# A change to a kernel

A Trainium2 kernel in Tile for eight cores. Each change is traced through the code before it is run; then its result is given, and at the end why.

## The inputs

From the reference program:

~~~python
D_MODEL = 1024
BATCH = 1
SEQ = 512
DEPTH = 1
CHUNK = 64
CONV_WIDTH = D_MODEL // 2
CONV_GROUPS = 8
CONV_K = 3
ATTN_HEADS = 8
HEAD_DIM = 64
ATTN_WIDTH = ATTN_HEADS * HEAD_DIM
N_BRANCH = 2
Q_BLOCK = 128
FFN_HIDDEN = 2816
FFN_CONV_K = 3
EPS = 1e-6
IN_SPLITS = (CONV_WIDTH, CONV_WIDTH, CONV_WIDTH, ATTN_WIDTH, ATTN_WIDTH, ATTN_WIDTH, ATTN_HEADS, N_BRANCH * D_MODEL)
IN_WIDTH = sum(IN_SPLITS)
kernel_name = "hybrid_gated_conv_fox_convffn"
_drawn_inputs = setup_float32
def setup_float32(seed: int = 0) -> dict:
    key = jax.random.key(0)
    ks = jax.random.split(key, 16)
    f32 = jnp.float32
    L = DEPTH
    x = jax.random.normal(ks[0], (BATCH, SEQ, D_MODEL), f32)
    norm_mix_g = 1.0 + 0.02 * jax.random.normal(ks[1], (L, D_MODEL), f32)
    w_in = jax.random.normal(ks[2], (L, D_MODEL, IN_WIDTH), f32) * D_MODEL ** -0.5
    b_f = 2.0 + 0.5 * jax.random.normal(ks[3], (L, ATTN_HEADS), f32)
    b_gate = 0.02 * jax.random.normal(ks[4], (L, N_BRANCH * D_MODEL), f32)
    conv_mix_w = jax.random.normal(ks[5], (L, CONV_K, CONV_WIDTH), f32) * CONV_K ** -0.5
    w_out_conv = jax.random.normal(ks[6], (L, CONV_WIDTH, D_MODEL), f32) * CONV_WIDTH ** -0.5
    w_out_attn = jax.random.normal(ks[7], (L, ATTN_WIDTH, D_MODEL), f32) * ATTN_WIDTH ** -0.5
    w_o = jax.random.normal(ks[8], (L, D_MODEL, D_MODEL), f32) * D_MODEL ** -0.5
    norm_ffn_g = 1.0 + 0.02 * jax.random.normal(ks[9], (L, D_MODEL), f32)
    w_up = jax.random.normal(ks[10], (L, D_MODEL, 2 * FFN_HIDDEN), f32) * D_MODEL ** -0.5
    conv_ffn_w = jax.random.normal(ks[11], (L, FFN_CONV_K, 2 * FFN_HIDDEN), f32) * FFN_CONV_K ** -0.5
    w_down = jax.random.normal(ks[12], (L, FFN_HIDDEN, D_MODEL), f32) * FFN_HIDDEN ** -0.5
    norm_f_g = 1.0 + 0.02 * jax.random.normal(ks[13], (D_MODEL,), f32)
    return {"x": x, "norm_mix_g": norm_mix_g, "w_in": w_in, "b_f": b_f, "b_gate": b_gate,
            "conv_mix_w": conv_mix_w, "w_out_conv": w_out_conv, "w_out_attn": w_out_attn,
            "w_o": w_o, "norm_ffn_g": norm_ffn_g, "w_up": w_up, "conv_ffn_w": conv_ffn_w,
            "w_down": w_down, "norm_f_g": norm_f_g}
def setup_float32(seed=0):
    import zlib
    import numpy as np
    out = dict(_drawn_inputs(seed))
    spreads = {}
    factors = {'norm_mix_g': 2.673, 'b_gate': 8.0, 'norm_ffn_g': 11.562, 'norm_f_g': 7.506}
    for name, (base, spread) in spreads.items():
        noise = np.random.default_rng([zlib.crc32(name.encode()), seed]).standard_normal(out[name].shape)
        drawn = base * np.exp(spread * noise) if base else spread * noise
        out[name] = __import__('jax').numpy.asarray(drawn.astype(out[name].dtype))
    for name, factor in factors.items():
        out[name] = (out[name] * factor).astype(out[name].dtype)
    return out
def setup_inputs():
    return {k: jnp.asarray(v).astype(jnp.bfloat16) for k, v in setup_float32(0).items()}
~~~

## The kernel

This version passes the check below.

~~~python
from concourse import mybir
import concourse.bass as bass
BF = mybir.dt.bfloat16
F32 = mybir.dt.float32
A = mybir.AluOpType
AF = mybir.ActivationFunctionType
AX = mybir.AxisListType
ET = mybir.EngineType
RG = [list(range(8))]
EIGHT = ("core_a", "core_b", "hbm")
EPS = 1e-6
NEG = -1e30
FOUR = ("core_a", "core_b")
def input_shard_spec():
    return {
        "b_f": (None, EIGHT),
        "conv_mix_w": (None, None, EIGHT),
        "w_out_conv": (None, None, EIGHT),
        "w_out_attn": (None, None, EIGHT),
        "w_o": (None, None, FOUR),
        "w_down": (None, None, FOUR),
        "norm_f_g": (FOUR,),
        "norm_ffn_g": (None, FOUR),
    }
def kernel(tc, ins, outs):
    nc = tc.nc
    ts, ds = bass.ts, bass.ds
    with (
        tc.sbuf_pool(name="sb", bufs=1) as sb,
        tc.psum_pool(name="ps", bufs=1) as ps,
        tc.manual_schedule(engines={ET.PE, ET.DVE, ET.Activation, ET.Pool, ET.SP}),
    ):
        def st(shape, dt=BF, name=None, tag=None):
            return sb.tile(shape, dt, name=name, tag=tag or name)
        def bank(b, name, shape=(128, 512), dt=F32):
            return ps.tile(list(shape), dt, name=name, tag=f"bank{b}")
        def after(ins_, *earlier):
            for e in earlier:
                tc.add_manual_dep(ins_.ins, e.ins.name, mybir.DependencyInfo(
                    mybir.DependencyClass.Sync, mybir.DependencyReason.DATA), reason="prefetch order")
        x, out = ins["x"][0], outs[0][0]
        win = ins["w_in"][0].rearrange("(k p) c -> p k c", p=128)
        xt = st([128, 4, 1024], name="xt")
        g8 = st([8, 128], name="g8")
        nc.sync.dma_start(out=xt[:, 0, :], in_=x[ts(0, 128), :])
        nc.scalar.dma_start(out=g8[:], in_=ins["norm_mix_g"][0].rearrange("(k p) -> k p", p=128))
        for i in range(1, 4):
            nc.sync.dma_start(out=xt[:, i, :], in_=x[ts(i, 128), :])
        pid = nc.sync.partition_id()
        pidg = nc.gpsimd.partition_id()
        pidv = nc.vector.partition_id()
        wq = st([128, 8, 193], name="wq")
        wc = st([128, 8, 192], name="wc")
        sm = st([16, 128], name="sm")
        cw = st([6, 352], name="cw")
        bf_ = st([128, 1], name="bf_")
        dmy = st([128, 2], F32, name="dmy")
        ident = st([128, 128], name="ident")
        nhalf = st([128, 4], F32, name="nhalf")
        epst = st([128, 1], F32, name="epst")
        wrm = st([128, 512], name="wrm")
        nc.vector.memset(wrm[:], 0.0)
        nc.gpsimd.memset(dmy[:], 0.0)
        nc.gpsimd.memset(epst[:], EPS)
        nc.gpsimd.memset(nhalf[:], -0.5)
        nc.gpsimd.memset(ident[:], 1.0)
        nc.gpsimd.affine_select(ident[:], ident[:], pattern=[[-1, 128]], compare_op=A.is_equal,
                                fill=0.0, base=0, channel_multiplier=1)
        nc.scalar.activation(dmy[:, 1:2], dmy[:, 0:1], AF.Softplus)
        nc.gpsimd.dma_start(out=wq[:, :, 192:193], in_=win[:, :, ds(pidg + 3072, 1)])
        nc.gpsimd.dma_start(out=bf_[:], in_=ins["b_f"][0:1, :].to_broadcast([128, 1]))
        for j in (2, 0, 1):
            nc.sync.dma_start(out=wq[:, :, ts(j, 64)], in_=win[:, :, ds(pid * 64 + 512 * (j + 3), 64)])
        for j in (1, 0, 2):
            nc.sync.dma_start(out=wc[:, :, ts(j, 64)], in_=win[:, :, ds(pid * 64 + 512 * j, 64)])
        wg = st([128, 8, 2, 128], name="wg")
        for j in (1, 0):
            nc.sync.dma_start(out=wg[:, :, j, :], in_=win[:, :, ds(pid * 128 + 3080 + 1024 * j, 128)])
        wz = st([128, 8, 128], name="wz")
        nc.sync.dma_start(out=wz[64:128], in_=ins["w_out_attn"][0].rearrange("(r p) d -> p r d", p=64))
        nc.sync.dma_start(out=wz[0:64], in_=ins["w_out_conv"][0].rearrange("(r p) d -> p r d", p=64))
        chain = []
        def pf(out_, in_, depth=3, deps=()):
            d = nc.sync.dma_start(out=out_, in_=in_)
            if len(chain) >= depth:
                after(d, chain[-depth])
            after(d, *deps)
            chain.append(d)
            return d
        nt = (128, 128, 96)
        wo = st([128, 8, 256], name="wo")
        wov = ins["w_o"][0].rearrange("(r p) d -> p r d", p=128)
        gfin = st([128, 256], name="gfin")
        wu = st([128, 8, 2, 352], name="wu")
        wuv = ins["w_up"][0].rearrange("(k p) (j c) -> p k j c", p=128, j=2)
        wd = st([128, 8, 3, 256], name="wd")
        wdv = ins["w_down"][0].rearrange("(r q) d -> q r d", r=8)
        for r in range(0, 8, 4):
            pf(wo[:, r : r + 4, :], wov[:, r : r + 4, :])
        for j in range(2):
            for k in range(0, 8, 2):
                pf(wu[:, k : k + 2, j, :], wuv[:, k : k + 2, j, ds(pid * 352, 352)])
        pf(gfin[:], ins["norm_f_g"][:].unsqueeze(0).to_broadcast([128, 256]))
        for s in range(3):
            for r in range(0, 8, 4):
                pf(wd[0 : nt[s], r : r + 4, s, :], wdv[s * 128 : s * 128 + nt[s], r : r + 4, :])
        H = range(2)
        hc = [ts(h, 256) for h in H]
        zo = st([128, 8, 512], name="zo")
        mr = [st([128, 8, 128], name=f"mr{h}") for h in H]
        hr = [st([128, 2, 8, 128], name=f"hr{h}") for h in H]
        s1r = [st([128, 8], F32, name=f"s1r{h}") for h in H]
        gr = [[st([128, 8, 128], name=f"gr{h}{s}") for s in range(3)] for h in H]
        fin = [st([128, 8, 256], name=f"fin{h}") for h in H]
        s2r = [st([128, 8], F32, name=f"s2r{h}") for h in H]
        shared = [zo[:]] + [b[h][:] for b in (mr, hr, s1r, fin, s2r) for h in H] + [g[:] for p in gr for g in p]
        with tc.collective(replica_groups=RG, shared_outs=shared, sems=24) as cc:
            sem_it = iter(cc.sems)
            def send(dst, src, **kw):
                s = next(sem_it)
                inc = cc.remote_dma_broadcast_einops(dst, src, remote_sem=s, **kw)
                cc.wait_inc(s, inc, acquire=[dst])
            def warm(n, b, cols=512):
                w = bank(b, f"warm{b}_{nc.next_id()}")
                for _ in range(n):
                    nc.tensor.matmul(w[:, 0:cols], lhsT=wrm[:, 0:128], rhs=wrm[:, 0:cols], start=True, stop=True)
            hT = st([128, 8, 512], name="hT")
            ss = st([128, 12], F32, name="ss")
            smc = st([128, 28], F32, name="smc")
            gmix, gffn, bgt, wmx = smc[:, 0:8], smc[:, 8:10], smc[:, 10:12], smc[:, 12:15]
            xn = [st([128, 1024], name=f"xn{i}") for i in range(4)]
            def square(i):
                sq = st([128, 1024], name=f"sq{i}", tag=f"sq{i % 2}")
                if i % 2 == 1:
                    nc.scalar.activation(sq[:], xt[:, i, :], AF.Square, scale=1 / 32, accum_out=ss[:, i : i + 1])
                    nc.scalar.activation(ss[:, 4 + i : 5 + i], ss[:, i : i + 1], AF.Identity, bias=epst[:])
                else:
                    nc.vector.scalar_tensor_tensor(sq[:], xt[:, i, :], 1 / 1024, xt[:, i, :], op0=A.mult,
                                                   op1=A.mult, accum_out=ss[:, i : i + 1])
                    nc.vector.tensor_scalar_add(ss[:, 4 + i : 5 + i], ss[:, i : i + 1], EPS)
            def rstd(i):
                nc.gpsimd.tensor_tensor(ss[:, 8 + i : 9 + i], ss[:, 4 + i : 5 + i], nhalf[:, 0:1], op=A.pow)
            def norm(i):
                nc.vector.tensor_scalar_mul(xn[i][:], xt[:, i, :], ss[:, 8 + i : 9 + i])
            ptx = [[bank(2 * h + q, f"ptx{h}{q}", (128, 4, 256), BF) for q in range(2)] for h in H]
            def flip(i):
                for k in range(8):
                    nc.tensor.transpose(ptx[i // 2][k // 4][:, k % 4, ts(i % 2, 128)], xn[i][:, ts(k, 128)], ident[:])
            def hevac(h, k, act):
                o, i, g = hT[:, k, hc[h]], ptx[h][k // 4][:, k % 4, :], gmix[:, k : k + 1]
                if act:
                    nc.scalar.activation(o, i, AF.Copy, scale=g)
                else:
                    nc.vector.tensor_scalar_mul(o, i, g)
            warm(10, 7)
            square(0)
            square(1)
            square(2)
            square(3)
            for i in range(4):
                rstd(i)
            smp = bank(6, "smp", (128, 64), BF)
            nc.tensor.transpose(smp[:, 0:8], g8[:], ident[0:8, 0:8])
            nc.vector.tensor_copy(gmix, smp[:, 0:8])
            norm(0)
            norm(1)
            flip(0)
            warm(2, 7)
            flip(1)
            norm(2)
            hevac(0, 0, False)
            hevac(0, 4, True)
            hevac(0, 1, False)
            hevac(0, 5, True)
            flip(2)
            norm(3)
            hevac(0, 2, False)
            hevac(0, 6, True)
            hevac(0, 3, False)
            hevac(0, 7, True)
            warm(2, 7)
            flip(3)
            for k in range(4):
                hevac(1, k, False)
                hevac(1, 4 + k, True)
            tri = st([128, 128], F32, name="tri")
            nc.gpsimd.memset(tri[:], 1.0)
            nc.gpsimd.affine_select(tri[:], tri[:], pattern=[[1, 128]], compare_op=A.is_ge,
                                    fill=0.0, base=0, channel_multiplier=-1)
            ones = st([128, 128], F32, name="ones")
            nc.gpsimd.memset(ones[:], 1.0)
            neg = st([128, 128], name="neg")
            nc.gpsimd.memset(neg[:], 0.0)
            nc.gpsimd.affine_select(neg[:], neg[:], pattern=[[-1, 128]], compare_op=A.is_ge,
                                    fill=NEG, base=0, channel_multiplier=1)
            sel = st([8, 4, 128], name="sel")
            nc.gpsimd.memset(sel[:], 0.0)
            for j in range(2):
                nc.gpsimd.affine_select(sel[:], sel[:], pattern=[[-1, 4], [0, 128]], compare_op=A.not_equal,
                                        fill=1.0, base=-4 * j, channel_multiplier=1)
            nc.gpsimd.memset(sm[:], 0.0)
            pp = st([128, 514], name="pp")
            nc.gpsimd.memset(pp[:, 0:2], 0.0)
            onesb = st([128, 128], name="onesb")
            nc.gpsimd.memset(onesb[:], 1.0)
            us = [st([128, 2, 514], name=f"us{s}") for s in range(3)]
            for s in range(3):
                nc.gpsimd.memset(us[s][:, :, 0:2], 0.0)
            nc.gpsimd.dma_start(out=sm[0:2, :], in_=ins["norm_ffn_g"][0].rearrange("(k p) -> k p", p=128))
            nc.gpsimd.dma_start(out=sm[2:4, :],
                                in_=ins["b_gate"][0].rearrange("(j c) -> j c", j=2)[:, ds(pidg * 128, 128)])
            nc.gpsimd.dma_start(out=sm[4:7, 64:128], in_=ins["conv_mix_w"][0])
            for t in range(3):
                nc.gpsimd.dma_start(
                    out=cw[2 * t : 2 * t + 2, :],
                    in_=ins["conv_ffn_w"][0, t].rearrange("(h c) -> h c", h=2)[:, ds(pidg * 352, 352)])
            pvf = bank(4, "pvf", (128, 4, 65))
            for i in range(4):
                for k in range(8):
                    nc.tensor.matmul(pvf[:, i, :], lhsT=hT[:, k, ts(i, 128)], rhs=wq[:, k, 128:193],
                                     start=k == 0, stop=k == 7)
            nb = st([128, 1], F32, name="nb")
            nc.vector.tensor_scalar_mul(nb[:], bf_[:], -1.0)
            sp = st([128, 4], F32, name="sp")
            nc.scalar.activation(sp[:], pvf[:, :, 64], AF.Softplus, scale=-1.0, bias=nb[:])
            nc.scalar.activation(dmy[:, 1:2], dmy[:, 0:1], AF.Exp)
            v = st([128, 4, 64], name="v")
            nc.vector.tensor_copy(v[:], pvf[:, :, 0:64])
            pqk = bank(5, "pqk")
            def accum(dst, lhs, h, ks=range(8)):
                for k in ks:
                    nc.tensor.matmul(dst, lhsT=lhs(k), rhs=hT[:, k, hc[h]], start=k == 0, stop=k == 7)
            qT, kT = st([64, 512], name="qT"), st([64, 512], name="kT")
            accum(pqk[:, hc[0]], lambda k: wq[:, k, 0:128], 0)
            nc.vector.tensor_copy(kT[:, hc[0]], pqk[64:128, hc[0]])
            nc.vector.tensor_scalar_mul(qT[:, hc[0]], pqk[0:64, hc[0]], 0.125)
            pC = bank(6, "pC", (128, 4))
            nc.tensor.matmul(pC[:], lhsT=tri[:], rhs=sp[:], start=True, stop=False)
            for b in range(3):
                nc.tensor.matmul(pC[:, b + 1 : 4], lhsT=ones[:], rhs=sp[:, b : b + 1].to_broadcast([128, 3 - b]),
                                 start=False, stop=b == 2)
            c2 = st([128, 2, 4], name="c2")
            nc.vector.tensor_copy(c2[:, 0, :], pC[:])
            nc.vector.tensor_sub(c2[:, 1, :], pC[:], c2[:, 0, :])
            accum(pqk[:, hc[1]], lambda k: wq[:, k, 0:128], 1)
            pct = bank(7, "pct", (8, 128), BF)
            nc.tensor.transpose(pct[:], c2[:].rearrange("p a b -> p (a b)"), ident[:])
            cT = st([8, 128], name="cT")
            nc.vector.tensor_copy(cT[:], pct[:])
            nc.scalar.activation(qT[:, hc[1]], pqk[0:64, hc[1]], AF.Copy, scale=0.125)
            nc.vector.tensor_copy(kT[:, hc[1]], pqk[64:128, hc[1]])
            P, PT = [None] * 4, [None] * 4
            sts = [st([128, 3], F32, name=f"sts{i}") for i in range(4)]
            pc1 = bank(0, "pc1")
            pci = bank(1, "pci")
            S01 = bank(2, "S01")
            S = [S01[:, 0:128], S01[:, 128:384], None, None]
            pT012 = bank(6, "pT012", (128, 8, 128), BF)
            pT = [pT012[:, 0:1], pT012[:, 1:3], pT012[:, 3:6], None]
            pou = bank(5, "pou")
            zs = st([128, 512], name="zs")
            def scores(i):
                for b in range(i + 1):
                    nc.tensor.matmul(S[i][:, ts(b, 128)], lhsT=sel[:, b, :], rhs=cT[:], start=True, stop=False)
                    nc.tensor.matmul(S[i][:, ts(b, 128)], lhsT=qT[:, ts(i, 128)], rhs=kT[:, ts(b, 128)],
                                     start=False, stop=b < i)
                nc.tensor.matmul(S[i][:, ts(i, 128)], lhsT=ident[:], rhs=neg[:], start=False, stop=True)
            def smax(i):
                nc.vector.tensor_reduce(sts[i][:, 0:1], S[i], axis=AX.X, op=A.max, negate=True)
            def expo(i):
                P[i] = st([128, (i + 1) * 128], name=f"P{i}")
                nc.scalar.activation(P[i][:], S[i], AF.Exp, bias=sts[i][:, 0:1], accum_out=sts[i][:, 1:2])
            def pnorm(i):
                nc.vector.reciprocal(sts[i][:, 2:3], sts[i][:, 1:2])
                nc.vector.tensor_scalar_mul(P[i][:], P[i][:], sts[i][:, 2:3])
            def pflip(i):
                if i == 3:
                    pT[3] = bank(7, "pT3", (128, 4, 128), BF)[:]
                for b in range(i + 1):
                    nc.tensor.transpose(pT[i][:, b, :], P[i][:, ts(b, 128)], ident[:])
            def pevac(i, act=False):
                PT[i] = st([128, i + 1, 128], name=f"PT{i}")
                (nc.scalar.copy if act else nc.vector.tensor_copy)(PT[i][:], pT[i])
            def pv(i):
                for b in range(i + 1):
                    nc.tensor.matmul(pou[64:128, ts(i, 128)], lhsT=v[:, b, :], rhs=PT[i][:, b, :],
                                     start=b == 0, stop=b == i)
            def osend(h):
                nc.scalar.copy(zs[64:128, hc[h]], pou[64:128, hc[h]])
                send(zo[64:128, :, hc[h]], zs[64:128, hc[h]], repeat="R p f -> S p R f")
            def conv_in(h):
                accum(pc1[:, hc[h]], lambda k: wc[:, k, 0:128], h)
                accum(pci[64:128, hc[h]], lambda k: wc[:, k, 128:192], h)
            ccs = st([128, 512], name="ccs")
            def conv_mul(h):
                nc.scalar.copy(ccs[64:128, hc[h]], pc1[64:128, hc[h]])
                nc.vector.tensor_mul(pp[64:128, 2 + h * 256 : 258 + h * 256], pci[64:128, hc[h]], ccs[64:128, hc[h]])
            def conv_pe(h):
                for t in range(3):
                    nc.tensor.matmul(pou[0:64, hc[h]], lhsT=dgm[64:128, t, :],
                                     rhs=pp[64:128, t + h * 256 : t + h * 256 + 256], start=t == 0, stop=t == 2)
            cbs = st([64, 512], name="cbs")
            def zsend(h):
                nc.vector.tensor_mul(zs[0:64, hc[h]], pou[0:64, hc[h]], cbs[:, hc[h]])
                send(zo[0:64, :, hc[h]], zs[0:64, hc[h]], repeat="R p f -> S p R f")
            tg = [st([128, 512], name=f"tg{j}") for j in range(2)]
            pg = {}
            def gate(j, h):
                if j not in pg:
                    pg[j] = bank((3, 2)[j], f"pg{j}")
                accum(pg[j][:, hc[h]], lambda k: wg[:, k, j, :], h)
            def gate_act(j, h):
                nc.scalar.activation(tg[j][:, hc[h]], pg[j][:, hc[h]], AF.Tanh, scale=0.5, bias=hb[:, j : j + 1])
            scores(0)
            scores(1)
            smax(0)
            expo(0)
            S[2] = bank(3, "S2", (128, 384))[:]
            S[3] = bank(4, "S3")[:]
            smax(1)
            scores(2)
            scores(3)
            expo(1)
            accum(pc1[:, hc[0]], lambda k: wc[:, k, 0:128], 0)
            smax(2)
            nc.scalar.copy(ccs[64:128, hc[0]], pc1[64:128, hc[0]])
            pnorm(0)
            expo(2)
            pflip(0)
            accum(pci[64:128, hc[0]], lambda k: wc[:, k, 128:192], 0)
            pnorm(1)
            smax(3)
            pevac(0, True)
            pflip(1)
            expo(3)
            smp2 = bank(7, "smp2", (128, 64), BF)
            nc.tensor.transpose(smp2[:, 0:7], sm[0:7, :], ident[0:7, 0:7])
            pevac(1)
            nc.vector.tensor_copy(smc[:, 8:15], smp2[:, 0:7])
            pv(0)
            pv(1)
            osend(0)
            pnorm(2)
            pflip(2)
            hb = st([128, 2], F32, name="hb")
            nc.vector.tensor_scalar_mul(hb[:], bgt, 0.5)
            dgm = st([128, 3, 64], name="dgm")
            for t in range(3):
                nc.vector.tensor_scalar_mul(dgm[64:128, t, :], ident[64:128, 64:128], wmx[64:128, t : t + 1])
            accum(pc1[:, hc[1]], lambda k: wc[:, k, 0:128], 1)
            nc.scalar.copy(ccs[64:128, hc[1]], pc1[64:128, hc[1]])
            nc.scalar.copy(cbs[:, hc[0]], pc1[0:64, hc[0]])
            nc.vector.tensor_mul(pp[64:128, 2:258], pci[64:128, hc[0]], ccs[64:128, hc[0]])
            pevac(2)
            pnorm(3)
            conv_pe(0)
            pflip(3)
            pv(2)
            nc.vector.tensor_mul(zs[0:64, hc[0]], pou[0:64, hc[0]], cbs[:, hc[0]])
            send(zo[0:64, :, hc[0]], zs[0:64, hc[0]], repeat="R p f -> S p R f")
            accum(pci[64:128, hc[1]], lambda k: wc[:, k, 128:192], 1)
            pevac(3)
            pv(3)
            osend(1)
            nc.scalar.copy(cbs[:, hc[1]], pc1[0:64, hc[1]])
            nc.vector.tensor_mul(pp[64:128, 258:514], pci[64:128, hc[1]], ccs[64:128, hc[1]])
            gate(1, 0)
            conv_pe(1)
            nc.vector.tensor_mul(zs[0:64, hc[1]], pou[0:64, hc[1]], cbs[:, hc[1]])
            send(zo[0:64, :, hc[1]], zs[0:64, hc[1]], repeat="R p f -> S p R f")
            gate(0, 0)
            gate_act(1, 0)
            gate_act(0, 0)
            pa = bank(4, "pa")
            py = bank(7, "py")
            m1 = st([128, 2, 256], F32, name="m1")
            m2 = st([128, 2, 256], F32, name="m2")
            ms = [st([128, 4, 2, 128], name=f"ms{h}") for h in H]
            def y(h):
                for r in range(8):
                    nc.tensor.matmul(py[:, hc[h]], lhsT=wz[0:64, r, :], rhs=zo[0:64, r, hc[h]],
                                     start=r == 0, stop=r == 7)
                    nc.tensor.matmul(pa[:, hc[h]], lhsT=wz[64:128, r, :], rhs=zo[64:128, r, hc[h]],
                                     start=r == 0, stop=r == 7)
                nc.vector.scalar_tensor_tensor(m1[:, h], tg[0][:, hc[h]], 1.0, py[:, hc[h]], op0=A.add, op1=A.mult)
                nc.vector.scalar_tensor_tensor(m2[:, h], tg[1][:, hc[h]], 1.0, pa[:, hc[h]], op0=A.add, op1=A.mult)
                m0 = ms[h][:].rearrange("p d b t -> p d (b t)")
                nc.vector.tensor_add(m0[:, 0], m1[:, h], m2[:, h])
                nc.vector.tensor_copy(m0[:, 1:4], m0[:, 0:1].to_broadcast([128, 3, 256]))
                send(mr[h][:], ms[h][:].rearrange("p d b t -> p (d b) t"), rearrange="R p S t -> S p R t")
            px = bank(0, "px")
            pth = bank(1, "pth", (128, 4, 128), BF)
            xob = st([128, 2, 256], name="xob")
            x1b = st([128, 2, 256], name="x1b")
            x1 = st([128, 2, 256], F32, name="x1")
            hs = st([128, 2, 2, 128], name="hs")
            junk = st([128, 256], name="junk")
            s1 = st([128, 2], F32, name="s1")
            xflat = xt[:].rearrange("p i d -> p (i d)")
            gffb = gffn.unsqueeze(2).to_broadcast([128, 2, 128])
            def x1_pe(h):
                for r in range(8):
                    nc.tensor.matmul(px[:, hc[h]], lhsT=mr[h][:, r, :], rhs=wo[:, r, :], start=r == 0, stop=r == 7)
            def x1_out(h):
                nc.vector.scalar_tensor_tensor(x1b[:, h], px[:, hc[h]], 0.5, xob[:, h], op0=A.mult, op1=A.add)
                for j in range(2):
                    nc.tensor.transpose(pth[:, 2 * h + j, :], x1b[:, h, ts(j, 128)], ident[:])
                nc.vector.tensor_tensor(hs[:, h], pth[:, 2 * h : 2 * h + 2, :], gffb, op=A.mult)
                for j in range(2):
                    send(hr[h][:, j], hs[:, h, j, :], repeat="R p t -> S p R t")
                nc.vector.scalar_tensor_tensor(x1[:, h], px[:, hc[h]], 0.5, xob[:, h], op0=A.mult, op1=A.add)
                nc.scalar.activation(junk[:], x1[:, h], AF.Square, scale=1 / 32, accum_out=s1[:, h : h + 1])
                send(s1r[h][:], s1[:, h : h + 1], repeat="R p f -> S p (R f)")
            rt = st([128, 2, 6], F32, name="rt")
            rh = st([128, 2, 4], name="rh")
            dr = st([128, 2, 4, 128], name="dr")
            prb = bank(1, "prb")
            rb = st([128, 512], F32, name="rb")
            def inv_a(h):
                nc.vector.tensor_reduce(rt[:, h, 0:2], s1r[h][:].rearrange("p (d b) -> p b d", b=2), axis=AX.X, op=A.add)
                nc.vector.tensor_scalar_add(rt[:, h, 2:4], rt[:, h, 0:2], EPS)
                nc.gpsimd.tensor_tensor(rt[:, h, 4:6], rt[:, h, 2:4], nhalf[:, 0:2], op=A.pow)
            def inv_b(h):
                nc.vector.tensor_copy(rh[:, h, 0:2], rt[:, h, 4:6])
                nc.vector.tensor_sub(rh[:, h, 2:4], rt[:, h, 4:6], rh[:, h, 0:2])
                nc.vector.tensor_tensor(dr[:, h], ident[:].unsqueeze(1).to_broadcast([128, 4, 128]),
                                        rh[:, h, :].unsqueeze(2).to_broadcast([128, 4, 128]), op=A.mult)
                for q in range(2):
                    nc.tensor.matmul(prb[:, hc[h]], lhsT=onesb[:],
                                     rhs=dr[:, h, 2 * q : 2 * q + 2].rearrange("p b t -> p (b t)"),
                                     start=q == 0, stop=q == 1)
                nc.scalar.copy(rb[:, hc[h]], prb[:, hc[h]])
            pup, pcv = {}, {}
            def up(h, s, jjs=range(2)):
                n = nt[s]
                if (h, s) not in pup:
                    pup[h, s] = bank(((2, 3, 4), (5, 2, 3))[h][s], f"pup{h}{s}", (128, 2, 256))
                for jj in jjs:
                    for j in range(2):
                        for d in range(4):
                            nc.tensor.matmul(pup[h, s][0:n, j, :], lhsT=wu[:, 2 * d + jj, j, s * 128 : s * 128 + n],
                                             rhs=hr[h][:, jj, 2 * d : 2 * d + 2, :], start=jj == 0 and d == 0 and j == 0,
                                             stop=jj == 1 and d == 3 and j == 1)
            def evac(h, s):
                n = nt[s]
                nc.vector.tensor_mul(us[s][0:n, :, 2 + 256 * h : 258 + 256 * h], pup[h, s][0:n],
                                     rb[0:n, hc[h]].unsqueeze(1).to_broadcast([n, 2, 256]))
            def conv(h, s):
                n = nt[s]
                pcv[h, s] = bank(6 + (s + h) % 2, f"pcv{h}{s}", (128, 2, 256))
                for j in range(2):
                    for t in range(3):
                        nc.tensor.matmul(pcv[h, s][0:n, j, :], lhsT=dg[0:n, s, 2 * t + j, 0:n],
                                         rhs=us[s][0:n, j, t + 256 * h : t + 256 * h + 256], start=t == 0, stop=t == 2)
            def glu(h, s):
                n = nt[s]
                sa = st([128, 256], name=f"sa{h}{s}", tag=f"sa{s}")
                g = st([128, 4, 2, 128], name=f"gs{h}{s}")
                g0 = g[0:n].rearrange("p d b t -> p d (b t)")
                nc.scalar.activation(sa[0:n, :], pcv[h, s][0:n, 0, :], AF.Silu)
                nc.vector.tensor_mul(g0[:, 0], pcv[h, s][0:n, 1, :], sa[0:n, :])
                nc.vector.tensor_copy(g0[:, 1:4], g0[:, 0:1].to_broadcast([n, 3, 256]))
                send(gr[h][s][0:n], g[0:n].rearrange("p d b t -> p (d b) t"), rearrange="R p S t -> S p R t")
            pdn = bank(0, "pdn")
            def down(h, s):
                for r in range(8):
                    nc.tensor.matmul(pdn[:, hc[h]], lhsT=gr[h][s][0 : nt[s], r, :], rhs=wd[0 : nt[s], r, s, :],
                                     start=s == 0 and r == 0, stop=s == 2 and r == 7)
            x2 = st([128, 2, 256], F32, name="x2")
            xg = st([128, 2, 256], name="xg")
            s2 = st([128, 2], F32, name="s2")
            def x2_out(h):
                nc.vector.tensor_add(x2[:, h], pdn[:, hc[h]], x1[:, h])
                nc.scalar.activation(junk[:], x2[:, h], AF.Square, scale=1 / 32, accum_out=s2[:, h : h + 1])
                nc.vector.tensor_mul(xg[:, h], x2[:, h], gfin[:])
                send(s2r[h][:], s2[:, h : h + 1], repeat="R p f -> S p (R f)")
                send(fin[h][:], xg[:, h], repeat="R p f -> S p R f")
            rt2 = st([128, 2, 6], F32, name="rt2")
            fo = st([128, 2, 2, 4, 256], name="fo")
            def last(h):
                nc.vector.tensor_reduce(rt2[:, h, 0:2], s2r[h][:].rearrange("p (d b) -> p b d", b=2), axis=AX.X, op=A.add)
                nc.vector.tensor_scalar_add(rt2[:, h, 2:4], rt2[:, h, 0:2], EPS)
                nc.gpsimd.tensor_tensor(rt2[:, h, 4:6], rt2[:, h, 2:4], nhalf[:, 0:2], op=A.pow)
                fv = fin[h][:].rearrange("p (d b) c -> p b d c", b=2)
                nc.vector.tensor_scalar_mul(fo[:, h, 0], fv[:, 0], rt2[:, h, 4:5])
                nc.scalar.activation(fo[:, h, 1], fv[:, 1], AF.Copy, scale=rt2[:, h, 5:6])
                for b in range(2):
                    (nc.sync if b == 0 else nc.scalar).dma_start(
                        out=out[ts(2 * h + b, 128), :], in_=fo[:, h, b].rearrange("p d c -> p (d c)"))
            nc.vector.tensor_copy(xob[:, 0], xflat[:, ds((pidv % 2) * 1024 + (pidv // 2) * 256, 256)])
            nc.vector.tensor_copy(xob[:, 1], xflat[:, ds((pidv % 2) * 1024 + (pidv // 2) * 256 + 2048, 256)])
            y(0)
            gate(1, 1)
            gate_act(1, 1)
            gate(0, 1)
            gate_act(0, 1)
            nc.scalar.activation(dmy[:, 1:2], dmy[:, 0:1], AF.Silu)
            y(1)
            x1_pe(0)
            x1_out(0)
            pcw = bank(6, "pcw", (128, 3, 6), BF)
            for s in range(3):
                nc.tensor.transpose(pcw[0 : nt[s], s, :], cw[:, s * 128 : s * 128 + nt[s]], ident[0:6, 0:6])
            cwc = st([128, 3, 6], F32, name="cwc")
            nc.vector.tensor_copy(cwc[:, 0:2, :], pcw[:, 0:2, :])
            nc.vector.tensor_copy(cwc[0:96, 2, :], pcw[0:96, 2, :])
            dg = st([128, 3, 6, 128], name="dg")
            for s in range(3):
                for q in range(6):
                    nc.scalar.activation(dg[0 : nt[s], s, q, 0 : nt[s]], ident[0 : nt[s], 0 : nt[s]], AF.Copy,
                                         scale=cwc[0 : nt[s], s, q : q + 1])
            x1_pe(1)
            inv_a(0)
            up(0, 0, (0,))
            x1_out(1)
            up(0, 0, (1,))
            inv_b(0)
            evac(0, 0)
            up(0, 1)
            evac(0, 1)
            conv(0, 0)
            inv_a(1)
            glu(0, 0)
            up(0, 2)
            evac(0, 2)
            conv(0, 1)
            inv_b(1)
            glu(0, 1)
            up(1, 0)
            evac(1, 0)
            conv(0, 2)
            glu(0, 2)
            up(1, 1)
            evac(1, 1)
            conv(1, 0)
            down(0, 0)
            glu(1, 0)
            up(1, 2)
            evac(1, 2)
            conv(1, 1)
            glu(1, 1)
            down(0, 1)
            conv(1, 2)
            glu(1, 2)
            down(0, 2)
            x2_out(0)
            down(1, 0)
            down(1, 1)
            last(0)
            down(1, 2)
            x2_out(1)
            last(1)
~~~

## The check

Each version is built for the chip and then run in the instruction-level simulator with its race detector on. The run must end, and the outputs must be finite and agree with the reference within bounds. A version can fail by a data race, a semaphore race, a deadlock, NaN or inf, wrong values, a read of memory that it has not written, or a refusal by the build. The simulator fills memory that was never written with NaN and refuses most reads of bytes that still belong to an earlier tile. Tile gives a tile its slot at its first write; tiles of one tag take their slots in the order in which the code first writes them, while other ready work may be reordered; a deadlock over slots is found when the kernel is built. The race detector takes semaphore waits and drains, with what follows from them, as order. Queue order serves between TensorE's matmuls and transposes, except in the row-tile case below; on another engine it does not order a compute instruction's write after an earlier compute instruction's read, whatever the distance. It also counts as data races, when nothing orders them, two engines on one PSUM bank and 32-partition quadrant, reads included; two matmuls from different row tiles of one tiling mode into one bank and quadrant; and two Pool instructions in which different Q7 cores both read or both write the same 16 partitions, the cores being counted from each operand's start partition. A wait on an engine's compute instruction covers its earlier compute instructions. Most reads of SBUF or PSUM bytes last written under another tensor's name are refused, padding included.

## Change 1, to the kernel above

~~~diff
--- before.py
+++ after.py
@@ -49,8 +49,8 @@
         pid = nc.sync.partition_id()
         pidg = nc.gpsimd.partition_id()
         pidv = nc.vector.partition_id()
-        wq = st([128, 8, 193], name="wq")
-        wc = st([128, 8, 192], name="wc")
+        wq = st([128, 8, 257], name="wq")
+        wc = st([128, 8, 128], name="wc")
         sm = st([16, 128], name="sm")
         cw = st([6, 352], name="cw")
         bf_ = st([128, 1], name="bf_")
@@ -67,12 +67,19 @@
         nc.gpsimd.affine_select(ident[:], ident[:], pattern=[[-1, 128]], compare_op=A.is_equal,
                                 fill=0.0, base=0, channel_multiplier=1)
         nc.scalar.activation(dmy[:, 1:2], dmy[:, 0:1], AF.Softplus)
-        nc.gpsimd.dma_start(out=wq[:, :, 192:193], in_=win[:, :, ds(pidg + 3072, 1)])
+        nc.gpsimd.dma_start(out=wq[:, :, 256:257], in_=win[:, :, ds(pidg + 3072, 1)])
         nc.gpsimd.dma_start(out=bf_[:], in_=ins["b_f"][0:1, :].to_broadcast([128, 1]))
-        for j in (2, 0, 1):
-            nc.sync.dma_start(out=wq[:, :, ts(j, 64)], in_=win[:, :, ds(pid * 64 + 512 * (j + 3), 64)])
-        for j in (1, 0, 2):
+        for j, c in ((2, 5), (3, 2), (0, 3), (1, 4)):
+            nc.sync.dma_start(out=wq[:, :, ts(j, 64)], in_=win[:, :, ds(pid * 64 + 512 * c, 64)])
+        for j in (1, 0):
             nc.sync.dma_start(out=wc[:, :, ts(j, 64)], in_=win[:, :, ds(pid * 64 + 512 * j, 64)])
+        nc.gpsimd.memset(sm[:], 0.0)
+        nc.sync.dma_start(out=sm[4:7, 64:128], in_=ins["conv_mix_w"][0])
+        nc.sync.dma_start(out=sm[0:2, :], in_=ins["norm_ffn_g"][0].rearrange("(k p) -> k p", p=128))
+        nc.sync.dma_start(out=sm[2:4, :], in_=ins["b_gate"][0].rearrange("(j c) -> j c", j=2)[:, ds(pid * 128, 128)])
+        for t in range(3):
+            nc.sync.dma_start(out=cw[2 * t : 2 * t + 2, :],
+                              in_=ins["conv_ffn_w"][0, t].rearrange("(h c) -> h c", h=2)[:, ds(pid * 352, 352)])
         wg = st([128, 8, 2, 128], name="wg")
         for j in (1, 0):
             nc.sync.dma_start(out=wg[:, :, j, :], in_=win[:, :, ds(pid * 128 + 3080 + 1024 * j, 128)])
@@ -80,7 +87,7 @@
         nc.sync.dma_start(out=wz[64:128], in_=ins["w_out_attn"][0].rearrange("(r p) d -> p r d", p=64))
         nc.sync.dma_start(out=wz[0:64], in_=ins["w_out_conv"][0].rearrange("(r p) d -> p r d", p=64))
         chain = []
-        def pf(out_, in_, depth=3, deps=()):
+        def pf(out_, in_, depth=5, deps=()):
             d = nc.sync.dma_start(out=out_, in_=in_)
             if len(chain) >= depth:
                 after(d, chain[-depth])
@@ -165,30 +172,27 @@
             norm(0)
             norm(1)
             flip(0)
-            warm(2, 7)
             flip(1)
             norm(2)
             hevac(0, 0, False)
-            hevac(0, 4, True)
-            hevac(0, 1, False)
             hevac(0, 5, True)
+            norm(3)
             flip(2)
-            norm(3)
-            hevac(0, 2, False)
+            flip(3)
             hevac(0, 6, True)
-            hevac(0, 3, False)
             hevac(0, 7, True)
-            warm(2, 7)
-            flip(3)
-            for k in range(4):
+            for k in range(1, 5):
+                hevac(0, k, False)
+            for k in range(5):
                 hevac(1, k, False)
-                hevac(1, 4 + k, True)
-            tri = st([128, 128], F32, name="tri")
+            for k in range(5, 8):
+                hevac(1, k, True)
+            tri = st([128, 128], name="tri")
             nc.gpsimd.memset(tri[:], 1.0)
             nc.gpsimd.affine_select(tri[:], tri[:], pattern=[[1, 128]], compare_op=A.is_ge,
                                     fill=0.0, base=0, channel_multiplier=-1)
-            ones = st([128, 128], F32, name="ones")
-            nc.gpsimd.memset(ones[:], 1.0)
+            onesb = st([128, 128], name="onesb")
+            nc.gpsimd.memset(onesb[:], 1.0)
             neg = st([128, 128], name="neg")
             nc.gpsimd.memset(neg[:], 0.0)
             nc.gpsimd.affine_select(neg[:], neg[:], pattern=[[-1, 128]], compare_op=A.is_ge,
@@ -198,61 +202,57 @@
             for j in range(2):
                 nc.gpsimd.affine_select(sel[:], sel[:], pattern=[[-1, 4], [0, 128]], compare_op=A.not_equal,
                                         fill=1.0, base=-4 * j, channel_multiplier=1)
-            nc.gpsimd.memset(sm[:], 0.0)
             pp = st([128, 514], name="pp")
             nc.gpsimd.memset(pp[:, 0:2], 0.0)
-            onesb = st([128, 128], name="onesb")
-            nc.gpsimd.memset(onesb[:], 1.0)
             us = [st([128, 2, 514], name=f"us{s}") for s in range(3)]
             for s in range(3):
                 nc.gpsimd.memset(us[s][:, :, 0:2], 0.0)
-            nc.gpsimd.dma_start(out=sm[0:2, :], in_=ins["norm_ffn_g"][0].rearrange("(k p) -> k p", p=128))
-            nc.gpsimd.dma_start(out=sm[2:4, :],
-                                in_=ins["b_gate"][0].rearrange("(j c) -> j c", j=2)[:, ds(pidg * 128, 128)])
-            nc.gpsimd.dma_start(out=sm[4:7, 64:128], in_=ins["conv_mix_w"][0])
-            for t in range(3):
-                nc.gpsimd.dma_start(
-                    out=cw[2 * t : 2 * t + 2, :],
-                    in_=ins["conv_ffn_w"][0, t].rearrange("(h c) -> h c", h=2)[:, ds(pidg * 352, 352)])
-            pvf = bank(4, "pvf", (128, 4, 65))
-            for i in range(4):
-                for k in range(8):
-                    nc.tensor.matmul(pvf[:, i, :], lhsT=hT[:, k, ts(i, 128)], rhs=wq[:, k, 128:193],
-                                     start=k == 0, stop=k == 7)
+            pvf = [bank((4, 7)[h], f"pvf{h}", (128, 2, 129)) for h in H]
+            vc = [st([128, 2, 128], name=f"vc{h}") for h in H]
             nb = st([128, 1], F32, name="nb")
+            sp = st([128, 4], F32, name="sp")
             nc.vector.tensor_scalar_mul(nb[:], bf_[:], -1.0)
-            sp = st([128, 4], F32, name="sp")
-            nc.scalar.activation(sp[:], pvf[:, :, 64], AF.Softplus, scale=-1.0, bias=nb[:])
+            for h in H:
+                for i in range(2):
+                    for k in range(8):
+                        nc.tensor.matmul(pvf[h][:, i, :], lhsT=hT[:, k, ts(2 * h + i, 128)], rhs=wq[:, k, 128:257],
+                                         start=k == 0, stop=k == 7)
+                nc.scalar.activation(sp[:, 2 * h : 2 * h + 2], pvf[h][:, :, 128], AF.Softplus, scale=-1.0, bias=nb[:])
+                nc.vector.tensor_copy(vc[h][:], pvf[h][:, :, 0:128])
             nc.scalar.activation(dmy[:, 1:2], dmy[:, 0:1], AF.Exp)
-            v = st([128, 4, 64], name="v")
-            nc.vector.tensor_copy(v[:], pvf[:, :, 0:64])
             pqk = bank(5, "pqk")
             def accum(dst, lhs, h, ks=range(8)):
                 for k in ks:
                     nc.tensor.matmul(dst, lhsT=lhs(k), rhs=hT[:, k, hc[h]], start=k == 0, stop=k == 7)
             qT, kT = st([64, 512], name="qT"), st([64, 512], name="kT")
+            sph = st([128, 2, 4], name="sph")
+            nc.vector.tensor_copy(sph[:, 0, :], sp[:])
+            nc.vector.tensor_sub(sph[:, 1, :], sp[:], sph[:, 0, :])
             accum(pqk[:, hc[0]], lambda k: wq[:, k, 0:128], 0)
-            nc.vector.tensor_copy(kT[:, hc[0]], pqk[64:128, hc[0]])
-            nc.vector.tensor_scalar_mul(qT[:, hc[0]], pqk[0:64, hc[0]], 0.125)
             pC = bank(6, "pC", (128, 4))
-            nc.tensor.matmul(pC[:], lhsT=tri[:], rhs=sp[:], start=True, stop=False)
-            for b in range(3):
-                nc.tensor.matmul(pC[:, b + 1 : 4], lhsT=ones[:], rhs=sp[:, b : b + 1].to_broadcast([128, 3 - b]),
-                                 start=False, stop=b == 2)
+            for q in range(2):
+                nc.tensor.matmul(pC[:], lhsT=tri[:], rhs=sph[:, q, :], start=q == 0, stop=False)
+                for b in range(3):
+                    nc.tensor.matmul(pC[:, b + 1 : 4], lhsT=onesb[:],
+                                     rhs=sph[:, q, b : b + 1].to_broadcast([128, 3 - b]),
+                                     start=False, stop=q == 1 and b == 2)
             c2 = st([128, 2, 4], name="c2")
             nc.vector.tensor_copy(c2[:, 0, :], pC[:])
             nc.vector.tensor_sub(c2[:, 1, :], pC[:], c2[:, 0, :])
-            accum(pqk[:, hc[1]], lambda k: wq[:, k, 0:128], 1)
-            pct = bank(7, "pct", (8, 128), BF)
+            nc.vector.tensor_copy(kT[:, hc[0]], pqk[64:128, hc[0]])
+            accum(pqk[:, hc[1]], lambda k: wq[:, k, 0:128], 1, range(0, 4))
+            pct = bank(6, "pct", (8, 128), BF)
             nc.tensor.transpose(pct[:], c2[:].rearrange("p a b -> p (a b)"), ident[:])
             cT = st([8, 128], name="cT")
+            accum(pqk[:, hc[1]], lambda k: wq[:, k, 0:128], 1, range(4, 8))
+            nc.vector.tensor_scalar_mul(qT[:, hc[0]], pqk[0:64, hc[0]], 0.125)
             nc.vector.tensor_copy(cT[:], pct[:])
             nc.scalar.activation(qT[:, hc[1]], pqk[0:64, hc[1]], AF.Copy, scale=0.125)
             nc.vector.tensor_copy(kT[:, hc[1]], pqk[64:128, hc[1]])
             P, PT = [None] * 4, [None] * 4
             sts = [st([128, 3], F32, name=f"sts{i}") for i in range(4)]
             pc1 = bank(0, "pc1")
-            pci = bank(1, "pci")
+            pci = bank(1, "pci", (128, 512), BF)
             S01 = bank(2, "S01")
             S = [S01[:, 0:128], S01[:, 128:384], None, None]
             pT012 = bank(6, "pT012", (128, 8, 128), BF)
@@ -278,22 +278,27 @@
                     pT[3] = bank(7, "pT3", (128, 4, 128), BF)[:]
                 for b in range(i + 1):
                     nc.tensor.transpose(pT[i][:, b, :], P[i][:, ts(b, 128)], ident[:])
-            def pevac(i, act=False):
+            def pevac01():
+                t = st([128, 3, 128], name="PT01")
+                nc.vector.tensor_copy(t[:], pT012[:, 0:3])
+                PT[0], PT[1] = t[:, 0:1], t[:, 1:3]
+            def pevac(i):
                 PT[i] = st([128, i + 1, 128], name=f"PT{i}")
-                (nc.scalar.copy if act else nc.vector.tensor_copy)(PT[i][:], pT[i])
+                nc.vector.tensor_copy(PT[i][:], pT[i])
             def pv(i):
                 for b in range(i + 1):
-                    nc.tensor.matmul(pou[64:128, ts(i, 128)], lhsT=v[:, b, :], rhs=PT[i][:, b, :],
+                    nc.tensor.matmul(pou[64:128, ts(i, 128)], lhsT=vc[b // 2][:, b % 2, 0:64], rhs=PT[i][:, b, :],
                                      start=b == 0, stop=b == i)
             def osend(h):
                 nc.scalar.copy(zs[64:128, hc[h]], pou[64:128, hc[h]])
                 send(zo[64:128, :, hc[h]], zs[64:128, hc[h]], repeat="R p f -> S p R f")
             def conv_in(h):
-                accum(pc1[:, hc[h]], lambda k: wc[:, k, 0:128], h)
-                accum(pci[64:128, hc[h]], lambda k: wc[:, k, 128:192], h)
+                accum(pc1[:, hc[h]], lambda k: wc[:, k, :], h)
+                for i in range(2):
+                    nc.tensor.transpose(pci[64:128, ts(2 * h + i, 128)], vc[h][:, i, 64:128], ident[:])
+                nc.scalar.copy(ccs[64:128, hc[h]], pc1[64:128, hc[h]])
             ccs = st([128, 512], name="ccs")
             def conv_mul(h):
-                nc.scalar.copy(ccs[64:128, hc[h]], pc1[64:128, hc[h]])
                 nc.vector.tensor_mul(pp[64:128, 2 + h * 256 : 258 + h * 256], pci[64:128, hc[h]], ccs[64:128, hc[h]])
             def conv_pe(h):
                 for t in range(3):
@@ -315,62 +320,60 @@
             scores(1)
             smax(0)
             expo(0)
+            smax(1)
+            expo(1)
+            conv_in(0)
             S[2] = bank(3, "S2", (128, 384))[:]
             S[3] = bank(4, "S3")[:]
-            smax(1)
+            smp2 = bank(7, "smp2", (128, 64), BF)
+            nc.tensor.transpose(smp2[:, 0:7], sm[0:7, :], ident[0:7, 0:7])
+            pcw = bank(7, "pcw", (128, 3, 6), BF)
+            for s in range(3):
+                nc.tensor.transpose(pcw[0 : nt[s], s, :], cw[:, s * 128 : s * 128 + nt[s]], ident[0:6, 0:6])
+            cwc = st([128, 3, 6], F32, name="cwc")
+            hb = st([128, 2], F32, name="hb")
+            dgm = st([128, 3, 64], name="dgm")
+            dg = st([128, 3, 6, 128], name="dg")
             scores(2)
             scores(3)
-            expo(1)
-            accum(pc1[:, hc[0]], lambda k: wc[:, k, 0:128], 0)
+            pnorm(0)
+            pnorm(1)
+            nc.vector.tensor_copy(smc[:, 8:15], smp2[:, 0:7])
+            for t in range(3):
+                nc.gpsimd.tensor_scalar_mul(dgm[64:128, t, :], ident[64:128, 64:128], wmx[64:128, t : t + 1])
+            conv_mul(0)
             smax(2)
-            nc.scalar.copy(ccs[64:128, hc[0]], pc1[64:128, hc[0]])
-            pnorm(0)
             expo(2)
             pflip(0)
-            accum(pci[64:128, hc[0]], lambda k: wc[:, k, 128:192], 0)
-            pnorm(1)
+            pflip(1)
+            pevac01()
             smax(3)
-            pevac(0, True)
-            pflip(1)
             expo(3)
-            smp2 = bank(7, "smp2", (128, 64), BF)
-            nc.tensor.transpose(smp2[:, 0:7], sm[0:7, :], ident[0:7, 0:7])
-            pevac(1)
-            nc.vector.tensor_copy(smc[:, 8:15], smp2[:, 0:7])
+            conv_pe(0)
             pv(0)
             pv(1)
             osend(0)
+            nc.scalar.copy(cbs[:, hc[0]], pc1[0:64, hc[0]])
             pnorm(2)
+            zsend(0)
+            nc.vector.tensor_scalar_mul(hb[:], bgt, 0.5)
+            nc.vector.tensor_copy(cwc[:, 0:2, :], pcw[:, 0:2, :])
+            nc.vector.tensor_copy(cwc[0:96, 2, :], pcw[0:96, 2, :])
+            gate(1, 0)
+            gate_act(1, 0)
             pflip(2)
-            hb = st([128, 2], F32, name="hb")
-            nc.vector.tensor_scalar_mul(hb[:], bgt, 0.5)
-            dgm = st([128, 3, 64], name="dgm")
-            for t in range(3):
-                nc.vector.tensor_scalar_mul(dgm[64:128, t, :], ident[64:128, 64:128], wmx[64:128, t : t + 1])
-            accum(pc1[:, hc[1]], lambda k: wc[:, k, 0:128], 1)
-            nc.scalar.copy(ccs[64:128, hc[1]], pc1[64:128, hc[1]])
-            nc.scalar.copy(cbs[:, hc[0]], pc1[0:64, hc[0]])
-            nc.vector.tensor_mul(pp[64:128, 2:258], pci[64:128, hc[0]], ccs[64:128, hc[0]])
+            pnorm(3)
             pevac(2)
-            pnorm(3)
-            conv_pe(0)
+            gate(0, 0)
+            gate_act(0, 0)
             pflip(3)
             pv(2)
-            nc.vector.tensor_mul(zs[0:64, hc[0]], pou[0:64, hc[0]], cbs[:, hc[0]])
-            send(zo[0:64, :, hc[0]], zs[0:64, hc[0]], repeat="R p f -> S p R f")
-            accum(pci[64:128, hc[1]], lambda k: wc[:, k, 128:192], 1)
             pevac(3)
+            conv_in(1)
             pv(3)
             osend(1)
             nc.scalar.copy(cbs[:, hc[1]], pc1[0:64, hc[1]])
-            nc.vector.tensor_mul(pp[64:128, 258:514], pci[64:128, hc[1]], ccs[64:128, hc[1]])
-            gate(1, 0)
-            conv_pe(1)
-            nc.vector.tensor_mul(zs[0:64, hc[1]], pou[0:64, hc[1]], cbs[:, hc[1]])
-            send(zo[0:64, :, hc[1]], zs[0:64, hc[1]], repeat="R p f -> S p R f")
-            gate(0, 0)
-            gate_act(1, 0)
-            gate_act(0, 0)
+            conv_mul(1)
             pa = bank(4, "pa")
             py = bank(7, "py")
             m1 = st([128, 2, 256], F32, name="m1")
@@ -386,10 +389,12 @@
                 nc.vector.scalar_tensor_tensor(m2[:, h], tg[1][:, hc[h]], 1.0, pa[:, hc[h]], op0=A.add, op1=A.mult)
                 m0 = ms[h][:].rearrange("p d b t -> p d (b t)")
                 nc.vector.tensor_add(m0[:, 0], m1[:, h], m2[:, h])
-                nc.vector.tensor_copy(m0[:, 1:4], m0[:, 0:1].to_broadcast([128, 3, 256]))
+                nc.vector.tensor_copy(m0[:, 1], m0[:, 0])
+                nc.scalar.copy(m0[:, 2], m0[:, 0])
+                nc.vector.tensor_copy(m0[:, 3], m0[:, 0])
                 send(mr[h][:], ms[h][:].rearrange("p d b t -> p (d b) t"), rearrange="R p S t -> S p R t")
             px = bank(0, "px")
-            pth = bank(1, "pth", (128, 4, 128), BF)
+            pth = bank(6, "pth", (128, 4, 128), BF)
             xob = st([128, 2, 256], name="xob")
             x1b = st([128, 2, 256], name="x1b")
             x1 = st([128, 2, 256], F32, name="x1")
@@ -459,7 +464,9 @@
                 g0 = g[0:n].rearrange("p d b t -> p d (b t)")
                 nc.scalar.activation(sa[0:n, :], pcv[h, s][0:n, 0, :], AF.Silu)
                 nc.vector.tensor_mul(g0[:, 0], pcv[h, s][0:n, 1, :], sa[0:n, :])
-                nc.vector.tensor_copy(g0[:, 1:4], g0[:, 0:1].to_broadcast([n, 3, 256]))
+                nc.vector.tensor_copy(g0[:, 1], g0[:, 0])
+                nc.scalar.copy(g0[:, 2], g0[:, 0])
+                nc.vector.tensor_copy(g0[:, 3], g0[:, 0])
                 send(gr[h][s][0:n], g[0:n].rearrange("p d b t -> p (d b) t"), rearrange="R p S t -> S p R t")
             pdn = bank(0, "pdn")
             def down(h, s):
@@ -492,29 +499,24 @@
             y(0)
             gate(1, 1)
             gate_act(1, 1)
+            conv_pe(1)
+            zsend(1)
+            for s in range(3):
+                for q in range(6):
+                    nc.gpsimd.tensor_scalar_mul(dg[0 : nt[s], s, q, 0 : nt[s]], ident[0 : nt[s], 0 : nt[s]],
+                                                cwc[0 : nt[s], s, q : q + 1])
+            x1_pe(0)
             gate(0, 1)
             gate_act(0, 1)
             nc.scalar.activation(dmy[:, 1:2], dmy[:, 0:1], AF.Silu)
+            x1_out(0)
             y(1)
-            x1_pe(0)
-            x1_out(0)
-            pcw = bank(6, "pcw", (128, 3, 6), BF)
-            for s in range(3):
-                nc.tensor.transpose(pcw[0 : nt[s], s, :], cw[:, s * 128 : s * 128 + nt[s]], ident[0:6, 0:6])
-            cwc = st([128, 3, 6], F32, name="cwc")
-            nc.vector.tensor_copy(cwc[:, 0:2, :], pcw[:, 0:2, :])
-            nc.vector.tensor_copy(cwc[0:96, 2, :], pcw[0:96, 2, :])
-            dg = st([128, 3, 6, 128], name="dg")
-            for s in range(3):
-                for q in range(6):
-                    nc.scalar.activation(dg[0 : nt[s], s, q, 0 : nt[s]], ident[0 : nt[s], 0 : nt[s]], AF.Copy,
-                                         scale=cwc[0 : nt[s], s, q : q + 1])
+            up(0, 0, (0,))
             x1_pe(1)
             inv_a(0)
-            up(0, 0, (0,))
-            x1_out(1)
             up(0, 0, (1,))
             inv_b(0)
+            x1_out(1)
             evac(0, 0)
             up(0, 1)
             evac(0, 1)
~~~

### Trace

1. Hunks in diff order.
- `wq` becomes 257 columns and `wc` 128; the third conv projection moves into `wq` columns 128+64..256.
- The `sm` and `cw` loads move from the Pool queue to SP; `memset(sm)` moves earlier.
- `pf` depth goes from 3 to 5.
- `hevac` is split differently between DVE and ACT; two `warm` calls go.
- `tri` becomes bf16, `ones` goes, `onesb` moves up.
- `pvf` becomes two tiles (banks 4, 7); `vc` replaces `v`; `sph` is a bf16 pair.
- `pct` moves to bank 6; `pci` is bf16; `pevac01` is new.
- `smp2` and `pcw` both use bank 7 before `scores(2)`; `dgm` and `dg` move to Pool.
- `ms` and `gs` copies are split over DVE and ACT; `pth` moves to bank 6.
- `conv_pe(1)`, `zsend(1)`, `x1_*`, `y(1)` and `up(0,0)` are reordered.

2. Columns. Pairs `((2, 5), (3, 2), (0, 3), (1, 4))` place v (2560) at 128:192, conv part 2 (1024) at 192:256, q (1536) at 0:64 and k (2048) at 64:128. Column 256 is the forget column 3072. `pvf[h][:, i, :]` reads 128:257, so v is 0:64, conv 64:128, forget 128. `sp` reads 128 and `vc` reads 0:128. The tile takes 2·129·4 = 1032 bytes, inside one 2 KiB bank. The indices agree.

3. Small loads. `memset(sm)` precedes the three SP loads, and `smp2` reads rows 0:7, all written. `cw` rows 0:6 are loaded before `pcw`. Neither read meets unwritten bytes.

4. `hevac`. h=0 covers 0,5,6,7,1,2,3,4; h=1 covers 0..7. Tile `ptx[h][1]` is now read by DVE (k=4) and ACT (k=5..7). This is one tensor in one bank, and the dependency tracker orders a same-bank pair of engines within a tensor. Both flips of each half precede its reads.

5. `pC`. q=0 opens with `start=q == 0` over all four columns; every later matmul accumulates, the last at q=1, b=2. Both operands are bf16, and hi plus lo keep about 16 bits. The `ones` name has no remaining user: both `pC` and `inv_b` use `onesb`.

6. `pqk` second half is split into k 0..3 and 4..7. `start=k == 0` occurs once, and the transpose between them goes to bank 6. The first half is finished, so clearing its bits loses nothing. `pct` follows both reads of `pC`, since it transposes `c2`; `cT` reads it before `pflip(0)` writes `pT012`.

7. `pci`. The transpose of `vc[h][:, i, 64:128]`, [128, 64], gives [64, 128] in `pci[64:128]`, bf16 in and out, even runs. `conv_mul` reads bf16 PSUM, which DVE may read.

8. Bank 7: can the slot deadlock? `pcw` is first written before the code reaches `tensor_copy(smc[:, 8:15], smp2[:, 0:7])`. So PE stops at `pcw` until DVE does that copy. DVE items ahead of it include `smax(0)`, `smax(1)`, `pnorm(0)` and `pnorm(1)`; these need `scores(0)`, `scores(1)` and two exponentials, all ahead of `pcw` on PE and ACT. `scores(2)` stands behind `pcw` on PE, but `smax(2)` stands behind the copy on DVE. No cycle follows. `cwc` reads `pcw` before `pflip(3)` writes `pT3`; `pevac(3)` precedes `py`.

9. Banks 1 and 6 later. `pth` is used through `x1_out(1)`, and `conv(0, 0)` takes bank 6 afterwards. `prb` takes bank 1 after `conv_mul(1)`. `up(0, 0, (0,))` takes bank 2 after `gate_act(0, 1)` and reads `hr[0]` after `x1_out(0)` sends it.

10. PE/DVE order around `conv_pe(0)`. It needs `dgm` and `pp`; Pool needs `smc`, which DVE writes from `smp2`. All stand earlier, so nothing waits on itself. The semaphore count stays 2+2+2+6+6+4 = 22 of 24.

11. `dgm` on Pool: `nc.gpsimd.tensor_scalar_mul(dgm[64:128, t, :], ident[64:128, 64:128], wmx[64:128, t : t + 1])`. Operands lie in SBUF, so legality holds. But the operands start at partition 64, while every earlier Pool instruction starts at 0. Counted from the start partition, core 0 writes 64:80, core 1 writes 80:96, up to core 3 at 112:128. A 128-partition Pool write has core 4 on 64:80 and core 7 on 112:128. The Trainium skill's GPSIMD page states that consecutive Pool instructions are no barrier between Q7 cores; a core starts the next instruction when its own share is done. So each earlier Pool instruction in which different Q7 cores write, or read, the same 16 partitions as `dgm` does needs a wait or an explicit drain that orders it before `dgm`.

12. Which Pool writes precede `dgm`? In order: `ident`, `rstd`, `tri`, `onesb`, `neg`, `sel`, `memset(pp[:, 0:2])`, three `memset(us[s][:, :, 0:2])`, then `dgm`. `dgm` waits for DVE's `smc` copy. That copy follows PE's `smp2`, itself after `scores(1)`, which waited on `sel` and `neg`. A wait on `sel` covers the compute instructions that are earlier on Pool. `pp` and `us` stand after `sel`. Does anything wait on them by then? `conv_mul(0)` writes `pp` columns 2:258, not 0:2, and stands after the copy. `conv_pe(0)`, which reads columns 0:2, itself needs `dgm`. `us` is first read in `conv(0, 0)`, far later. The Pool DMAs that stood here are removed. No printed line orders these four memsets before `dgm`.

13. Consequence: `memset(us[2])` writes partitions 64:128 by cores 4..7 and `dgm` t=0 writes them by cores 0..3, with no printed wait between them. The bytes differ, but the check names the 16 partitions and counts even two reads, so distinct tensors do not clear the pair as worded. The old code ran this multiply on DVE.

14. `dg` against `dgm`: `dg` starts at 0 and reads `ident` by core 4 at 64:80. Its `cwc` comes from DVE after `zsend(0)`'s multiply, which waits for `conv_pe(0)`, which waits for `dgm`. This pair is ordered.

15. Remaining copies in `y` and `glu` fill d=0..3 before the send. SBUF growth is about zero: `vc` adds 512 bytes, `tri` and `ones` give back 768.

16. Weighing. Values, slots, banks and sends close. The one place left open is Pool: the `pp` and `us` memsets against the partition-64 `dgm`, with no printed wait between them. The forecast is a data race there; the residual doubt is whether the detector demands overlapping bytes as well.

Verdict before the run: it fails with a data race (chance of passing: 36 in 100).

### Result

The version passed the check.

## Why change 1 passed

A near version deadlocked:

~~~text
concourse.bass_interp.DeadlockException: Deadlock detected!
Tile prb_579 (needed by I-731, InstMatmult from kernel.py::434) is waiting for a slot of tag 'bank1' of pool 'ps' (bufs=1); all of that tag's slots are held by pth_569.
If the tiles on a line above must be live at the same time, raise bufs= for their tag or give some of them another tag.
Core 0, ins I-732, InstMatmult from kernel.py::434 deadlocked waiting for instruction I-731, InstMatmult from kernel.py::434 to start in instruction I-732
Core 0, ins I-733, InstTensorCopy from kernel.py::437 deadlocked waiting for instruction I-732, InstMatmult from kernel.py::434 to complete in instruction I-733
[cut]
~~~

From that version to this one:

~~~diff
--- before.py
+++ after.py
@@ -395,5 +395,5 @@
                 send(mr[h][:], ms[h][:].rearrange("p d b t -> p (d b) t"), rearrange="R p S t -> S p R t")
             px = bank(0, "px")
-            pth = bank(1, "pth", (128, 4, 128), BF)
+            pth = bank(6, "pth", (128, 4, 128), BF)
             xob = st([128, 2, 256], name="xob")
             x1b = st([128, 2, 256], name="x1b")
~~~

The near version breaks at bank 1. This change moves `inv_b(0)` ahead of `x1_out(1)`. `inv_b(0)` makes the first write of `prb = bank(1, "prb")`. `pth` is used by both `x1_out(0)` and `x1_out(1)`, so it keeps its slot until the second call's multiply has read it. PE follows the written order.

In the near version `pth` is in bank 1 as well. The `prb` matmul then needs the slot that `pth` holds, while the transposes that finish with `pth` stand behind that matmul on PE. The message says this: `prb_579`, needed by I-731, waits for `bank1`, whose slots "are held by pth_569"; I-732 waits for I-731 to start. I-733 is likely the copy into `rb`.

`pth = bank(6, "pth", (128, 4, 128), BF)` breaks the cycle. Bank 1 then goes from `pci`, last read in `conv_mul(1)`, to `prb`. Bank 6 goes from `pT012`, last read in `pevac(2)`, to `pth`, and to `pcv00` only in `conv(0, 0)`, after `x1_out(1)`. `pcw` had been in bank 6 and is now in bank 7.

Before the change `x1_out(1)` stood ahead of `inv_b(0)`, which made the shared bank safe. The deciding rule, one slot per tag taken at first write, comes from Tile and the message.

The trace in hindsight. Step 13 produced the wrong forecast. It took a reported race as following from different cores on partitions 64 to 127 with no printed wait. The run reports none.

Step 11 counts the cores correctly, and no printed line orders the `us` memsets before `dgm`. Step 12's list of earlier Pool writes leaves out the memsets of `dmy`, `epst`, `nhalf` and `sm`; all four stand before `sel`, so the wait on `sel` covers them and the argument does not change. The printed code does show that `us`, `pp` and `dgm` share no bytes, but whether that cleared the pair or the builder added an order is not shown. The simulator pass does not settle the chip.

Step 9 is right about `pth`, `prb` and `hr[0]`, but it misnames the line that frees bank 2: `bank((3, 2)[j], f"pg{j}")` puts `pg[1]` there, so its last read is `gate_act(1, 1)`, while `gate_act(0, 1)` reads bank 3. It also never says that `inv_b(0)` now precedes `x1_out(1)`, which makes the bank move necessary. Step 15's net figure stands: `vc` takes 1024 bytes where `v` took 512. The count of 22 sends also stands.

To carry over. When a manually scheduled change moves the first write of one PSUM tile ahead of the last use of another, check that the two do not share a bank tag with one slot, and recheck both the old and the new bank's order of owners.
